# A change to a kernel

A Trainium2 kernel in raw Bass. Each change is traced through the code before it is run; then its result is given, and at the end why.

## The inputs

From the reference program:

~~~python
D_MODEL = 1024
BATCH = 1
SEQ = 512
DEPTH = 2
CHUNK = 64
SB_BLOCK = 128
EPS = 1e-6
GLA_HEADS = 4
GLA_HEAD_K = 64
GLA_HEAD_V = 128
GLA_DK = GLA_HEADS * GLA_HEAD_K
GLA_DV = GLA_HEADS * GLA_HEAD_V
GLA_GATE_RANK = 16
GLA_GATE_NORMALIZER = 16.0
SB_HEADS = 8
SB_HEAD_DIM = 64
SB_D = SB_HEADS * SB_HEAD_DIM
MIX_WIDTH = GLA_DV + SB_D
IN_WIDTH = 2 * GLA_DK + 2 * GLA_DV + GLA_GATE_RANK + 3 * SB_D
CONV_WIDTH = 31
D_FF = -(-8 * D_MODEL // (3 * 256)) * 256
N_EVEN = (DEPTH + 1) // 2
N_ODD = DEPTH // 2
N_MIXERS = 2
HEAD_DIM = 64
V_DIM = 2 * HEAD_DIM
N_HEADS = D_MODEL // V_DIM
QK_WIDTH = N_HEADS * 2 * HEAD_DIM
V_WIDTH = N_HEADS * V_DIM
ROT_DIM = HEAD_DIM // 4
ROPE_THETA = 500000.0
Q_BLOCK = 128
CONV_WIDTH_2 = 3
CONV_DIM = D_MODEL
D_FF_2 = 4 * D_MODEL
N_ATTN = (DEPTH + 1) // 2
N_CONV = DEPTH // 2
_drawn_inputs = setup_inputs
def setup_inputs(seed=0):
    out = dict(first_inputs(seed))
    for name, value in second_inputs(seed + 1).items():
        if name != "x":
            out[name + "_2"] = value
    return out
def setup_inputs(seed=0):
    import zlib
    import numpy as np
    out = dict(_drawn_inputs(seed))
    spreads = {}
    factors = {'hy_sb_q_norm': 4.013,
     'hy_sb_k_norm': 4.421,
     'attn_lambda_q2_2': 7.912,
     'attn_lambda_k2_2': 6.676,
     'attn_subln_g_2': 4.758,
     'norm_mixer_post_2': 3.661,
     'norm_mlp_pre_2': 3.684,
     'norm_mlp_post_2': 3.978,
     'attn_lambda_q1_2': 64.0,
     'attn_lambda_k1_2': 8.0}
    for name, (base, spread) in spreads.items():
        noise = np.random.default_rng([zlib.crc32(name.encode()), seed]).standard_normal(out[name].shape)
        drawn = base * np.exp(spread * noise) if base else spread * noise
        out[name] = __import__('jax').numpy.asarray(drawn.astype(out[name].dtype))
    for name, factor in factors.items():
        out[name] = (out[name] * factor).astype(out[name].dtype)
    return out
~~~

## The kernel

This version passes the check below. Parts that the changes do not touch are left out, as marked.

~~~python
from contextlib import ExitStack
import numpy as np
import concourse.bass as bass
from concourse import mybir
F32 = mybir.dt.float32
F32R = mybir.dt.float32r
ACT = mybir.ActivationFunctionType
ALU = mybir.AluOpType
AX = mybir.AxisListType
P = 128
T = 512
D = 1024
KB = D // P
TB = T // P
EPS = 1e-6
NEG = -1e30
LN_EXP = "natural_log_exp_and_others"
# ... lines 18 to 32 stand in the diff
T_PW1 = T_FF0 + 68
T_PW2 = T_PW1 + 16
T_FF1 = T_PW2 + 8
T_DV = T_FF1 + 68
T_DA = T_DV + 8
# ... lines 38 to 42 left out
NT = T_MLP1 + 64
assert T_SB + 8 == T_WO and NT % RING == 0
_cols = {}
# ... lines 46 to 49 left out
    _cols[_name] = _at
    _at += _n
NVEC = _at
# ... lines 53 to 59 left out
NEXACT = 5 * P
class Tile:
    def __init__(self, n, rounds=0):
        self.n, self.rounds = n, rounds
        self.slot = n % RING
    def plus(self, d):
        return Tile(self.n + d, self.rounds)
    @property
    def count(self):
        return self.rounds * RING + (self.n + 1)
# ... lines 70 to 76 stand in the diff
        def sb(name, shape, dt=F32, where=ctx):
            return where.enter_context(nc.sbuf_tensor(name, shape, dt))
        ps = ctx.enter_context(nc.psum_tensor("ps", [P, 8, 512], F32))
# ... lines 80 to 85 stand in the diff
        vec = sb("vec", [P, NVEC])
        const = sb("const", [P, NCONST])
        exact = sb("exact", [P, NEXACT], F32R)
        sq = sb("sq", [P, 2, T])
        acc = sb("acc", [P, T])
        lnb = sb("lnb", [P, T])
        rrow = sb("rrow", [P, T])
# ... lines 93 to 96 left out
        def cst(name, rows=slice(None), cols=None):
            a, n = _consts[name]
            return const[rows, a:a + (cols or n)]
        def cst_r(name):
            a, n = _consts[name]
            return exact[:, a:a + n]
        def col(name, j=0):
            a = _cols[name] + j
            return vec[:, a:a + 1] if isinstance(a, int) else vec[:, bass.ds(a, 1)]
        def block_of(x, q):
            return x[:, q] if isinstance(q, int) else x[:, bass.ds(q, 1)].rearrange("p a t -> p (a t)")
        def arena(**shapes):
            scope = ExitStack()
            with scope:
                return {k: scope.enter_context(nc.sbuf_tensor(k, [P] + list(v[:-1] if v[-1] is F32R else v),
                                                              F32R if v[-1] is F32R else F32))
                        for k, v in shapes.items()}
        A = {}
        hyb = ExitStack()
        with hyb:
            A["sv"] = sb("sv", [P, TB, T], F32, hyb)
            A.update(arena(glr=(T,), wg2=(256,), la=(TB, 256), gk=(TB, 256), gq=(2, T), wgl=(D, F32R),
                           gv=(TB, T), sr=(4, T), gt=(D,), dec=(2, 8), wgr=(D,), wgh=(D, F32R)))
            A.update(arena(_glr=(T,), _wg2=(256,), _la=(TB, 256), _gk=(TB, 256), _gq=(2, T), _wgl=(D,),
                           _gv=(TB, T), _sr=(4, T), _gt=(D,), _dec=(2, 8), S=(8, 2, P)))
            A.update(arena(sraw=(2, T), ssq=(2, T), srr=(2, T), sqn=(2, T), vp=(TB, P), _pad=(256,),
                           sl=(2, 1280), sp=(2, 1280), spl=(2, 1280, F32R)))
# ... lines 124 to 131 stand in the diff
        A.update(arena(m=(KB, T), mr=(2, T), mh=(2, T), cb=(2, T), cc=(2, T), cx=(2, T), uc=(2, T + 2),
                       cy=(2, T)))
        loaded = [sem(f"weight_loaded{s}") for s in range(RING)]
        whi_ready = sem("whi_ready")
        wlo_ready = sem("wlo_ready")
        tile_done = sem("tile_done")
        evac_done = sem("evac_done")
# ... lines 139 to 141 left out
        yh_ready, y_ready = sem("yh_ready"), sem("y_ready")
        sq_ready, acc_ready = sem("sq_ready"), sem("acc_ready")
        sum_ready = sem("sum_ready")
        colsum_ready = sem("colsum_ready")
        ln_ready, rrow_ready, rcol_ready = sem("ln_ready"), sem("rrow_ready"), sem("rcol_ready")
# ... lines 147 to 151 left out
        S = {}
        def s(name):
            if name not in S:
                S[name] = sem(name)
            return S[name]
        for n in ("exact_ready sb_sph sb_spl wglr_in wglr_hi wglr_lo glr_done glr_evac gate_x gate_abs gate_exp gate_ln la_ready suf_ready "
                  "kd_ready kend_ready dec_ready upd_ready state_ready go_ready gsq_ready gsum_ready "
# ... lines 159 to 165 stand in the diff
            s(n)
        for f in (0, 1):
            for n in ("silu", "hid"):
                s(f"ff{f}_{n}")
            s(f"mlp{f}_hid")
        block = ctx.enter_context(nc.Block())
        SUM = {"hyb": 0, "ff0": 1, "pw": 2, "lnvar": 3, "ff1": 4, "da": 5, "da_post": 6, "mlp0": 7, "mlp0_post": 8,
# ... lines 173 to 176 left out
        ACC, at = {}, 0
# ... lines 178 to 186 left out
        def _(sp):
            for name in CREDITED:
                sp.sem_inc(s(name), CREDIT)
            sp.dma_start(vec[:], vecs).then_inc(small_in[0], 16)
            def x_block(k):
                sp.dma_start(h[:, k], x_t[k * P:(k + 1) * P, :]).then_inc(x_in[k], 16)
            def first_tile(j):
                sp.dma_start(raw[:, j], stream[j]).then_inc(loaded[j], 16)
# ... lines 195 to 201 left out
            sp.dma_start(A["wgr"][:], w_glr).then_inc(s("wglr_in"), 16)
            x_block(4)
            x_block(5)
            first_tile(3)
            x_block(6)
# ... lines 207 to 217 stand in the diff
                else:
                    sp.wait_ge(h_added_pool, LAST_POOL.index(k) + 1)
                sp.dma_start(out_t[k * P:(k + 1) * P, :], h[:, k]).then_inc(stored, 16)
            sp.wait_ge(stored, 16 * KB)
        @block.scalar
        def _(act):
            def split_hi(t):
                if t.n + RING >= NT:
                    return
                a = t.plus(RING)
                act.wait_ge(loaded[a.slot], a.loaded)
                act.wait_ge(tile_done, t.count)
                act.activation(whi[:, a.slot], raw[:, a.slot], ACT.Copy).then_inc(whi_ready, 1)
            def square_block(name, k, src):
                if k < 2 and SUM[name]:
                    act.wait_ge(sum_ready, SUM[name])
# ... lines 234 to 236 left out
                act.activation(sq[:, k % 2], src, ACT.Square).then_inc(sq_ready, 1)
            def pre_block(name, k):
                act.activation(xh[:, k], h[:, k], ACT.Copy, scale=col("pre", 8 * PRE[name] + k)).then_inc(xh_ready, 1)
                square_block(name, k, h[:, k])
            def inv_rms(name, n, preload=True, bank=4, out=None):
                if preload:
                    act.preload_act_table_set(LN_EXP)
                act.wait_ge(sum_ready, SUM[name] + 1)
                if SUM[name]:
                    act.wait_ge(rrow_ready, SUM[name])
                act.activation(lnb[:], ps[:, bank], ACT.Ln, scale=1.0 / n, bias=EPS).then_inc(ln_ready, 1)
                act.wait_ge(ln_ready, SUM[name] + 1)
                act.activation(rrow[:] if out is None else out, lnb[:], ACT.Exp, scale=-0.5).then_inc(rrow_ready, 1)
# ... lines 250 to 303 left out
            act.activation(A["dec"][:], ps[:, 6, 0:16].rearrange("p (j n) -> p j n", j=2), ACT.Exp,
                           scale=1.0 / 16).then_inc(s("dec_ready"), 1)
# ... lines 306 to 319 left out
            def gla_rms(hh):
# ... lines 321 to 325 left out
                act.activation(A["S"][:, 2 * hh:2 * hh + 2].rearrange("p a j v -> p (a j v)"), lnb[:], ACT.Exp,
                               scale=-0.5).then_inc(s("grr_ready"), 1)
# ... lines 328 to 332 left out
            def rms_qk(p, c):
# ... lines 334 to 342 left out
                act.activation(A["srr"][:, c], lnb[:], ACT.Exp, scale=-0.5,
                               bias=float(-np.log(8.0)) if c == 0 else 0.0).then_inc(s("sb_rr"), 1)
# ... lines 345 to 397 left out
            def swiglu(f, t0, following):
                name = f"ff{f}"
                inv_rms(name, D)
                def up(g, i):
                    for u in (0, 1):
                        tg = Tile(t0 + 2 * u, g * 6 + i)
                        act.wait_ge(evac_done, tg.count)
                        act.activation(A["ts"][:, u], A["tg"][:, u], ACT.Silu).then_inc(s(name + "_silu"), 1)
                        split_hi(tg)
                        done = g * 8 + i * 2 + (u + 1)
                        act.wait_ge(s(name + "_hid"), done)
                        act.activation(block_of(yh, i * 2 + u), A["th"][:, u],
                                       ACT.Copy).then_inc(yh_ready, 1)
                        split_hi(tg.plus(1))
                with act.Fori(0, 2) as g:
                    with act.Fori(0, 4) as i:
                        up(g, i)
                    for k in range(KB):
                        split_hi(Tile(t0 + 16 + k, g * 6))
                with act.Fori(0, 3) as i:
                    up(2, i)
                for k in range(KB):
# ... lines 420 to 460 stand in the diff
            act.preload_act_table_set(LN_EXP)
            for j in range(3):
                if j == 2:
                    act.wait_ge(s("lam_s"), 1)
                    act.activation(lamt[:, 1], ps[:, 2, 0:2], ACT.Exp).then_inc(s("lam_e"), 1)
# ... lines 466 to 470 left out
            def head_pair(i, before, fill):
                def exps(e, u):
                    n, p, kv = 4 * e + u, u % 2, (u + 1) * P
                    act.wait_ge(s("da_max"), i * 8 + (n + 1))
                    for c in (0, 1):
                        act.activation(A["ex"][:, p, c, 0:kv], ps[:, 2 + 2 * p + c, 0:kv], ACT.Exp,
                                       bias=A["nm"][:, p, c:c + 1], accum_out=A["sm"][:, p, c:c + 1])\
                           .then_inc(s("da_exp"), 1)
                def copy_T(e, u):
                    n, kv, at = 4 * e + u, (u + 1) * P, P * u * (u + 1) // 2
                    act.wait_ge(s("da_T"), i * 8 + (n + 1))
                    act.activation(A["aT"][:, at:at + kv], ps[:, 6, 0:kv], ACT.Copy).then_inc(s("da_aT"), 1)
# ... lines 483 to 565 left out
        def _(dve):
            def split_lo(t):
                if t.n + RING >= NT:
                    return
                a = t.plus(RING)
                dve.wait_ge(whi_ready, a.count)
                dve.tensor_tensor(wlo[:, a.slot], raw[:, a.slot], whi[:, a.slot].bitcast(F32), ALU.subtract)\
                   .then_inc(wlo_ready, 1)
# ... lines 574 to 577 left out
            def scaled(dst, t, bank):
                dve.wait_ge(tile_done, t.count)
                dve.tensor_tensor(dst, ps[:, bank], rrow[:], ALU.mult).then_inc(evac_done, 1)
# ... lines 581 to 678 left out
                        dve.tensor_copy(A["S"][:, n, j], upd).then_inc(s("state_ready"), 1)
                    else:
                        dve.wait_ge(s("state_ready"), 2 * (n - 1) + j + 1)
                        dve.scalar_tensor_tensor(A["S"][:, n, j], A["S"][:, n - 1, j], A["dec"][:, j, n:n + 1], upd,
                                                 ALU.mult, ALU.add).then_inc(s("state_ready"), 1)
# ... lines 684 to 709 left out
                dve.scalar_tensor_tensor(A["sp"][:, hh], flat[:, b * 512:b * 512 + 1280], 0.0, A["sl"][:, hh],
                                         ALU.max, ALU.add).then_inc(s("sb_sp"), 1)
# ... lines 712 to 758 left out
            def swiglu(f, t0, following):
                name = f"ff{f}"
                dve.wait_ge(rrow_ready, SUM[name] + 1)
                def up(g, i):
                    for u in (0, 1):
# ... lines 764 to 768 left out
                        done = g * 8 + i * 2 + (u + 1)
                        dve.wait_ge(s(name + "_silu"), done)
                        dve.wait_ge(evac_done, tu.count)
                        dve.tensor_tensor(A["th"][:, u], A["ts"][:, u], A["tu"][:, u], ALU.mult)\
                           .then_inc(s(name + "_hid"), 1)
                        dve.wait_ge(yh_ready, g * 8 + i * 2 + (yh0 + u + 1))
                        at = bass.ds(i * 2 + u, 1)
                        dve.wait_ge(s(name + "_hid"), done)
                        dve.tensor_tensor(yl[:, at].rearrange("p a t -> p (a t)"), A["th"][:, u],
                                          yh[:, at].rearrange("p a t -> p (a t)").bitcast(F32), ALU.subtract)\
                           .then_inc(y_ready, 1)
# ... lines 780 to 786 left out
                with dve.Fori(0, 3) as i:
                    up(2, i)
                for k in range(KB):
                    add_to_h(Tile(t0 + 60 + k), k, following)
# ... lines 791 to 866 stand in the diff
            for k in range(KB):
                add_to_h(Tile(T_PW2 + k), k, "ff1", "b_pw2")
            swiglu(1, T_FF1, "da")
            a = _cols["lam"]
            dve.tensor_tensor(lamt[:, 0], vec[:, a:a + 4:2], vec[:, a + 1:a + 4:2], ALU.mult).then_inc(s("lam_p"), 1)
# ... lines 872 to 876 left out
            dve.wait_ge(rrow_ready, SUM["da"] + 1)
            dve.wait_ge(rcol_ready, 2)
            for r in range(2):
# ... lines 880 to 882 left out
                dve.wait_ge(tile_done, T_DV + 4 * r + 4)
                for t in range(TB):
                    dve.tensor_scalar(A["dv"][:, t, 512 * r:512 * r + 512], ps[:, 4 * (1 - r) + t], rcol[:, t:t + 1], None,
                                      ALU.mult).then_inc(evac_done, 1)
# ... lines 887 to 901 left out
            def head_pair(i, before, fill):
# ... lines 903 to 907 left out
                def combine(e, u):
                    n, p, kv = 4 * e + u, u % 2, (u + 1) * P
                    done = i * 8 + (n + 1)
# ... lines 911 to 971 left out
            def mlp(f, t0):
# ... lines 973 to 975 left out
                def up(g, i):
                    for j in range(4):
# ... lines 978 to 984 left out
                        done = g * 8 + i * 4 + (j + 1)
                        dve.wait_ge(s(name + "_hid"), done)
                        dve.wait_ge(yh_ready, g * 8 + i * 4 + (yh0 + j + 1))
                        at = bass.ds(i * 4 + j, 1)
# ... lines 989 to 1010 left out
            with dve.Fori(0, 2) as i:
                for u in range(4):
# ... lines 1013 to 1020 left out
                    at = i * 16 + 4 * u
# ... lines 1022 to 1047 left out
        def _(pool):
            def sum_squares(name):
                for k in range(KB - (name in BY_PE)):
                    pool.wait_ge(sq_ready, (SUM[name] - (SUM[name] > 3)) * KB + k + 1)
                    if k == 0:
                        if SUM[name]:
                            pool.wait_ge(sum_ready, SUM[name])
                            pool.wait_ge(acc_ready, ACC[name])
                        pool.tensor_copy(acc[:], sq[:, 0]).then_inc(acc_ready, 1)
                    else:
                        pool.wait_ge(acc_ready, ACC[name] + k)
                        pool.tensor_tensor(acc[:], acc[:], sq[:, k % 2], ALU.add).then_inc(acc_ready, 1)
            for p in range(SB_PAIRS):
                if p == 0:
                    pool.wait_ge(evac_done, T_SB)
# ... lines 1063 to 1065 left out
                for hh in (0, 1):
                    pool.wait_ge(s("sb_sp"), 2 * p + hh + 1)
                    for r in (0, 512, 896, 1024):
                        last = pool.tensor_tensor(A["sp"][:, hh, r:r + P], A["sp"][:, hh, r:r + P], cst("mask_sb"),
                                                  ALU.mult)
# ... lines 1071 to 1095 stand in the diff
                if not isinstance(pair, int) or pair:
                    pool.wait_ge(s("da_o"), pair * 2 + (e - 1) + CREDIT)
                pool.wait_ge(evac_done, T_DA)
                pool.tensor_copy(A["vh"][:, e], A["dv"][:, :, bass.ds(pair * 256 + e * 128, P)])\
                    .then_inc(s("da_vh"), 1)
            def rotated(pair, e, c):
                done = pair * 4 + (2 * e + c + 1)
                if not isinstance(pair, int) or pair:
                    pool.wait_ge(s("da_s"), pair * 8 + (4 * e - 4))
                pool.wait_ge(evac_done, done + T_DA)
                pool.tensor_tensor(A["dq"][:, e, c], A["draw"][:, c], cst("cos"), ALU.mult).then_inc(s("da_rc"), 1)
                pool.wait_ge(s("da_rc"), done)
                pool.wait_ge(s("da_shs"), done)
                pool.tensor_tensor(A["dq"][:, e, c], A["dq"][:, e, c], A["dsh"][:, c], ALU.add)\
                    .then_inc(s("da_qn"), 1)
# ... lines 1111 to 1124 left out
        def _(pe):
# ... lines 1126 to 1131 left out
            def tile(t, bank, hi, lo, ready=None, base=0, blocks=KB, free=None):
                pe.wait_ge(wlo_ready, t.count)
                if free is None:
                    if t.n >= RING:
                        pe.wait_ge(evac_done, t.count - RING)
                else:
                    pe.wait_ge(evac_done, free)
                w_h = whi[:, t.slot].rearrange("p (k n) -> p k n", k=KB)
                w_l = wlo[:, t.slot].rearrange("p (k n) -> p k n", k=KB)
                for k in range(blocks):
                    if ready is not None:
                        pe.wait_ge(ready, base + (k + 1))
                    mm = passes(ps[:, bank], w_h[:, k], w_l[:, k], hi[:, k], lo[:, k], k == 0, k == blocks - 1)
                mm.then_inc(tile_done, 1)
# ... lines 1146 to 1158 left out
            def wide(t, j, rows, cols, bank=0, free=None):
# ... lines 1160 to 1170 left out
                mm.then_inc(tile_done, 1)
            def row_sum(name, bank=4):
                if name in BY_PE:
                    pe.wait_ge(acc_ready, ACC[name] + KB - 1)
                    pe.matmul(ps[:, bank], cst("ones"), acc[:], start=True, stop=False)
                    pe.wait_ge(sq_ready, (SUM[name] - (SUM[name] > 3) + 1) * KB)
# ... lines 1177 to 1180 left out
                mm.then_inc(sum_ready, 1)
            def col_sum(name, bank=5):
                last_by_pe = name in BY_PE
                pe.wait_ge(acc_ready, ACC[name] + (KB - 1 if last_by_pe else ADDS[name]))
                if last_by_pe:
                    pe.wait_ge(sq_ready, (SUM[name] - (SUM[name] > 3) + 1) * KB)
                for tb in range(TB):
                    tok = slice(tb * P, (tb + 1) * P)
                    mm = pe.matmul(ps[:, bank, tb:tb + 1], acc[:, tok], cst("ones", cols=1), start=True,
                                   stop=not last_by_pe)
                    if last_by_pe:
                        mm = pe.matmul(ps[:, bank, tb:tb + 1], sq[:, 1, tok], cst("ones", cols=1), start=False, stop=True)
                mm.then_inc(colsum_ready, 1)
            def keep_clock(n):
                for _ in range(n):
                    pe.matmul(ps[:, 7], cst_r("ident"), exact[:, 0:T], start=True, stop=True)
            def first_round(t0, tiles, hi, lo, hi_ready, ready, base, name=None, tail=0):
                if name:
                    keep_clock(15)
                pe.wait_ge(wlo_ready, t0.plus(tiles - 1).count)
                pe.wait_ge(evac_done, t0.count - 1)
                w_h = [whi[:, j].rearrange("p (k n) -> p k n", k=KB) for j in range(tiles)]
                w_l = [wlo[:, j].rearrange("p (k n) -> p k n", k=KB) for j in range(tiles)]
                pe.wait_ge(hi_ready, base + 1)
                for j in range(tiles):
                    pe.matmul(ps[:, j], w_h[j][:, 0], hi[:, 0], start=True, stop=False)
                    pe.matmul(ps[:, j], w_l[j][:, 0], hi[:, 0], start=False, stop=False)
                pe.wait_ge(ready, base + 1)
                for j in range(tiles):
                    pe.matmul(ps[:, j], w_h[j][:, 0], lo[:, 0], start=False, stop=False)
                for k in range(1, KB - 1 - tail):
                    pe.wait_ge(ready, base + (k + 1))
                    for j in range(tiles):
                        passes(ps[:, j], w_h[j][:, k], w_l[j][:, k], hi[:, k], lo[:, k], False, False)
                for j in range(tiles):
                    for k in range(KB - 1 - tail, KB):
                        if j == 0:
                            pe.wait_ge(ready, base + (k + 1))
                        mm = passes(ps[:, j], w_h[j][:, k], w_l[j][:, k], hi[:, k], lo[:, k], False, k == KB - 1)
                    mm.then_inc(tile_done, 1)
                    if name and j == 1:
                        row_sum(name)
# ... lines 1223 to 1413 left out
            def swiglu(f, t0, y0):
# ... lines 1415 to 1425 left out
                with pe.Fori(0, 4) as i:
                    up(Tile(t0 + 24, i))
                down(Tile(t0 + 40), y0 + 8)
                with pe.Fori(0, 3) as i:
# ... lines 1430 to 1470 stand in the diff
            for j in range(4):
                if j == 2:
                    pe.wait_ge(evac_done, T_DV)
                    pe.wait_ge(s("lam_p"), 1)
                    pe.matmul(ps[:, 2, 0:2], cst("ones"), lamt[:, 0], start=True, stop=True).then_inc(s("lam_s"), 1)
# ... lines 1476 to 1480 left out
            pe.wait_ge(rrow_ready, SUM["da"] + 1)
# ... lines 1482 to 1485 left out
            def head_pair(i, before, fill):
                def scores(e, blocks):
                    pe.wait_ge(s("da_qn"), i * 4 + (2 * e + 2) + CREDIT)
                    for u in blocks:
                        n, kv = 4 * e + u, (u + 1) * P
                        if n >= 2:
                            pe.wait_ge(s("da_exp"), i * 16 + 2 * (n - 1) + CREDIT)
# ... lines 1493 to 1513 left out
                def values(e, u):
                    n, at = 4 * e + u, P * u * (u + 1) // 2
# ... lines 1516 to 1594 left out
Y0 = {"ff0": 4, "pw": 26, "ff1": 34, "da": 56, "mlp0": 64, "sc": 96, "mlp1": 104}
# ... lines 1596 to 1602 left out
def _stream(a):
# ... lines 1604 to 1615 left out
    def swiglu(f):
        out, at = [], 0
# ... lines 1618 to 1648 left out
def _vectors(a):
    f = np.zeros((P, NVEC), a["x"].dtype)
    def put(name, v, at=0):
# ... lines 1652 to 1668 left out
    put("sbq", np.tile(a["hy_sb_q_norm"][0], 2))
    put("sbk", np.tile(a["hy_sb_k_norm"][0], 2))
    put("subln", a["attn_subln_g_2"][0])
    f[:, _cols["conv_w"]:_cols["conv_w"] + 24] = a["conv_w_2"][0].reshape(3, KB, P).transpose(2, 1, 0).reshape(P, -1)
# ... lines 1673 to 1678 stand in the diff
    def put(name, v):
        at, n = _consts[name]
        f[:, at:at + n] = v
    put("ident", p == c)
    put("ones", 1.0)
# ... lines 1684 to 1700 left out
def kernel(**inputs):
# ... lines 1702 to 1705 left out
    glr = np.concatenate([w_in[:, 1536:1552], np.zeros((D, P - 16), w_in.dtype)], axis=1)
    arrays = {
        "x_t": np.ascontiguousarray(a["x"][0].T),
        "stream": _stream(a),
        "w_glr": np.ascontiguousarray(_narrow(glr, 0, 0)),
# ... lines 1711 to 1716 stand in the diff
    out_t = nc.dram_tensor("out_t", (D, T), F32, kind="ExternalOutput").ap()
    build(nc, *args, out_t)
    got = run_bass_kernel_spmd(nc, [arrays], core_ids=[0]).results[0]["out_t"]
    return np.ascontiguousarray(np.asarray(got).T)[None]
~~~

## The check

Each version is built for the chip and then run in the instruction-level simulator with its race detector on. The run must end, and the outputs must be finite and agree with the reference within bounds. A version can fail by a data race, a semaphore race, a deadlock, NaN or inf, wrong values, a read of memory that it has not written, or a refusal by the build. The simulator fills memory that was never written with NaN and refuses most reads of bytes that still belong to an earlier tile.

## Change 1, to the kernel above

~~~diff
--- before.py
+++ after.py
@@ -18,15 +18,21 @@
 RING = 4
 FIRST = 3
 TAPS = 31
-TAPS_PE = 6
-TAPS_POOL = 10
+SHIFTS = 4
+TAP_GROUPS = 6
+TAPS_PE = SHIFTS * TAP_GROUPS
+TAPS_OWN = TAPS - TAPS_PE
 PAD = TAPS - 1
+COPY = T + SHIFTS * (TAP_GROUPS - 1)
+TAPW = SHIFTS * TAP_GROUPS * 32
+PIVOT = 2
+CENTERED = 5
 FF_GROUPS = (8, 8, 6)
 MLP_GROUPS = 4
 SB_HEADS, DA_HEADS, GLA_HEADS = 8, 8, 4
 SB_PAIRS = SB_HEADS // 2
 CREDIT = 1
-CREDITED = "da_ln cv_padd da_qn cv_pe da_o da_exp da_aT da_rr da_ot".split()
+CREDITED = "da_ln da_qn da_o da_exp da_aT da_rr da_ot".split()
 LAMBDA_INIT = 0.2
 T_GQ, T_GV, T_GR, T_SV, T_SB, T_WO = 1, 4, 8, 12, 16, 24
 T_FF0 = T_WO + 8
@@ -70,7 +76,7 @@
     @property
     def loaded(self):
         return self.rounds * 16 + 16 * (self.n // RING + 1)
-def build(nc, x_t, stream, w_glr, w_gate, vecs, consts, out_t):
+def build(nc, x_t, stream, w_glr, w_gate, vecs, consts, taps, out_t):
     with ExitStack() as ctx:
         def sem(name):
             return ctx.enter_context(nc.semaphore(name))
@@ -80,6 +86,9 @@
         flat = ps[:].rearrange("p b c -> p (b c)")
         h = sb("h", [P, KB, T])
         xh, xl = sb("xh", [P, KB, T], F32R), sb("xl", [P, KB, T], F32R)
+        early = ExitStack()
+        with early:
+            tapw = sb("tapw", [P, KB, SHIFTS, TAP_GROUPS, 32], F32, early)
         yh, yl = sb("yh", [P, KB, T], F32R), sb("yl", [P, KB, T], F32R)
         raw = sb("raw", [P, RING, D])
         whi, wlo = sb("whi", [P, RING, D], F32R), sb("wlo", [P, RING, D], F32R)
@@ -124,8 +133,7 @@
             A.update(arena(_sraw=(2, T), _ssq=(2, T), _srr=(2, T), _sqn=(2, T), _vp=(TB, P), _pad2=(256,),
                            sph=(2, 1280, F32R)))
         A.update(arena(tg=(2, T), ts=(2, T), tu=(2, T), th=(2, T)))
-        A.update(arena(t1=(2, T), t2=(2, T), t3=(2, T), ub=(2, T + PAD), pr=(4, T), pa=(2, T), odd=(2, T),
-                       dg=(2, TAPS_PE, P), wt=(2, TAPS_PE), cv=(KB, T), mu=(T,)))
+        A.update(arena(t3=(2, T), ub=(2, T + PAD), u4=(3, SHIFTS, COPY), cv=(KB, T), mu=(T,), s1=(T,)))
         A.update(arena(dv=(TB, D), draw=(2, T), dsh=(2, T), dq=(2, 2, T), vh=(2, TB, P), ex=(2, 2, T),
                        da=(2, T), aT=(1280,), dot=(T,), nm=(2, 2), sm=(2, 2), rc=(2, 2),
                        r1=(2, 1)))
@@ -159,7 +167,8 @@
                   "gln_ready grr_ready gt_ready gy_ready silu_r "
                   "sb_sq sb_sum sb_ln sb_rr sb_qn sb_vp sb_z sb_abs sb_exp sb_ln2 sb_sp sb_mask sb_acc sb_w "
                   "sb_o sb_yh sb_yl "
-                  "var_mm cen_sq wt_ready pw_sg pw_u pw_zero dg_ready cv_pe cv_prod cv_padd cv_chain cv_done mu_sum mu_copied cen_ready ln_t ln_s "
+                  "taps_in u4_in0 u4_in1 u4_in2 pw_t1 pw_t2 pw_sg pw_u pw_zero cv_pe cv_chain cv_done piv_sum piv_mm piv_ready cen_ready cen_sq "
+                  "ln_s1 ln_acc mean_mm mean_neg mean_sq ln_var cen_again ln_t ln_s "
                   "lam_p lam_s lam_e lam_ready "
                   "da_sh da_shs da_rc da_qn da_vh da_s da_max da_exp da_rcp da_r1 da_t da_a da_T da_aT da_o da_sq da_sum "
                   "da_ln da_rr da_ot sc_u sc_y sc_zero").split():
@@ -207,11 +216,33 @@
             x_block(7)
             sp.dma_start(const[:], consts).then_inc(small_in[1], 16)
             sp.dma_start(A["wg2"][0:17, :], w_gate).then_inc(small_in[2], 16)
-            with sp.Fori(1, NT // RING) as r:
+            def load(r, j):
+                sp.wait_ge(wlo_ready, r * RING + (j + 1 - RING))
+                sp.dma_start(raw[:, j], stream[bass.ds(r * RING + j, 1)].rearrange("a p c -> (a p) c"))\
+                  .then_inc(loaded[j], 16)
+            def spread(b):
+                arrived = s(f"u4_in{b % 3}")
+                sp.wait_ge(s("pw_u"), b + 1)
+                if b >= 3:
+                    sp.wait_ge(s("cv_pe"), 4 * (b - 2))
+                for d in range(SHIFTS):
+                    for i in range(4):
+                        sp.dma_start(A["u4"][32 * d:32 * d + 32, b % 3, i], A["ub"][32 * i:32 * i + 32, b % 2, d:d + COPY])\
+                          .then_inc(arrived, 16)
+            with sp.Fori(1, (T_PW1 + 8) // RING) as r:
                 for j in range(RING):
-                    sp.wait_ge(wlo_ready, r * RING + (j + 1 - RING))
-                    sp.dma_start(raw[:, j], stream[bass.ds(r * RING + j, 1)].rearrange("a p c -> (a p) c"))\
-                      .then_inc(loaded[j], 16)
+                    load(r, j)
+            sp.wait_ge(tile_done, T_PW1)
+            sp.dma_start(tapw[:], taps.rearrange("p (b i m c) -> p b i m c", b=KB, i=SHIFTS, m=TAP_GROUPS))\
+              .then_inc(s("taps_in"), 16)
+            for b in range(KB):
+                n = T_PW1 + 8 + 2 * b
+                load(n // RING, n % RING)
+                load(n // RING, n % RING + 1)
+                spread(b)
+            with sp.Fori((T_PW1 + 24) // RING, NT // RING) as r:
+                for j in range(RING):
+                    load(r, j)
             for k in range(KB):
                 if k in LAST_DVE:
                     sp.wait_ge(h_added, 8 * 3 + LAST_DVE.index(k) + 1)
@@ -420,41 +451,41 @@
                     down_tile(Tile(t0 + 60 + k), k, following)
             swiglu(0, T_FF0, "pw")
             inv_rms("pw", D)
-            with act.Fori(0, 4) as i:
-                act.preload_act_table_set("sigmoid_and_others")
-                for u in (0, 1):
-                    split_hi(Tile(T_PW1 + 2 * u, i))
-                    t = Tile(T_PW1 + 2 * u + 1, i)
-                    act.wait_ge(evac_done, t.count)
-                    act.activation(A["t3"][:, u], A["t2"][:, u], ACT.Sigmoid,
-                                   bias=vec[:, bass.ds(i * 2 + (_cols["b_pw1"] + 8 + u), 1)]).then_inc(s("pw_sg"), 1)
-                    split_hi(t)
-                    act.wait_ge(s("pw_u"), i * 2 + (u + 1))
-                    adds = TAPS_POOL - 1
-                    for m in range(TAPS_POOL):
-                        k = TAPS_PE + m
-                        free = max(m - 4, 1) if m >= 4 else 0
-                        act.wait_ge(s("cv_padd"), i * (2 * adds) + (u * adds + free) + CREDIT)
-                        act.activation(A["pr"][:, (u * TAPS_POOL + m) % 4], A["ub"][:, u, k:k + T], ACT.Copy,
-                                       scale=vec[:, bass.ds(i * (2 * TAPS) + (_cols["w_dw"] + u * TAPS + k), 1)])\
-                           .then_inc(s("cv_prod"), 1)
-            act.preload_act_table_set(LN_EXP)
-            for k in range(KB):
+            act.preload_act_table_set("sigmoid_and_others")
+            def cen_square(k):
                 act.wait_ge(s("cen_ready"), k + 1)
                 if k >= 2:
-                    act.wait_ge(s("var_mm"), k - 1)
+                    act.wait_ge(s("ln_acc"), max(k - 2, 1))
                 else:
                     act.wait_ge(sum_ready, SUM["lnvar"])
                 act.activation(sq[:, k % 2], A["cv"][:, k], ACT.Square).then_inc(s("cen_sq"), 1)
-            inv_rms("lnvar", D, preload=False)
+            for b in range(KB):
+                split_hi(Tile(T_PW1 + 2 * b))
+                t = Tile(T_PW1 + 2 * b + 1)
+                act.wait_ge(s("pw_t2"), b + 1)
+                if b >= 2:
+                    act.wait_ge(s("pw_u"), b - 1)
+                act.activation(A["t3"][:, b % 2], ps[:, t.slot], ACT.Sigmoid, bias=col("b_pw1", 8 + b))\
+                   .then_inc(s("pw_sg"), 1)
+                split_hi(t)
+                for k in {5: (0, 1), 6: (2, 3), 7: (4,)}.get(b, ()):
+                    cen_square(k)
+            act.preload_act_table_set(LN_EXP)
+            for k in range(CENTERED, KB):
+                cen_square(k)
+            act.wait_ge(s("ln_var"), 1)
+            act.wait_ge(rrow_ready, SUM["lnvar"])
+            act.activation(lnb[:], A["t3"][:, 0], ACT.Ln, bias=EPS).then_inc(ln_ready, 1)
+            act.wait_ge(ln_ready, SUM["lnvar"] + 1)
+            act.activation(rrow[:], lnb[:], ACT.Exp, scale=-0.5).then_inc(rrow_ready, 1)
             for k in range(KB):
                 act.wait_ge(s("ln_t"), k + 1)
                 if k >= 2:
                     act.wait_ge(y_ready, Y0["pw"] + k - 1)
-                act.activation(A["t2"][:, k % 2], A["t1"][:, k % 2], ACT.Silu, bias=col("ln_b", k))\
+                act.activation(A["u4"][:, 1, k % 2, 0:T], A["u4"][:, 0, k % 2, 0:T], ACT.Silu, bias=col("ln_b", k))\
                    .then_inc(s("ln_s"), 1)
                 act.wait_ge(s("ln_s"), k + 1)
-                act.activation(yh[:, k], A["t2"][:, k % 2], ACT.Copy).then_inc(yh_ready, 1)
+                act.activation(yh[:, k], A["u4"][:, 1, k % 2, 0:T], ACT.Copy).then_inc(yh_ready, 1)
             for k in range(KB):
                 down_tile(Tile(T_PW2 + k), k, "ff1")
             swiglu(1, T_FF1, "da")
@@ -791,76 +822,140 @@
             swiglu(0, T_FF0, "pw")
             dve.memset(A["ub"][:, :, 0:PAD], 0.0).then_inc(s("pw_zero"), 1)
             dve.wait_ge(rrow_ready, SUM["pw"] + 1)
-            first_own = TAPS_PE + TAPS_POOL
-            own = TAPS - first_own
-            steps = own + 2
-            def gated(i, u):
-                ta = Tile(T_PW1 + 2 * u, i)
-                scaled(A["t1"][:, u], ta, ta.slot)
-                split_lo(ta)
-                scaled(A["t2"][:, u], ta.plus(1), ta.slot + 1)
-                dve.wait_ge(s("pw_sg"), i * 2 + (u + 1))
-                dve.wait_ge(evac_done, ta.count)
+            def take_value(b):
+                t = Tile(T_PW1 + 2 * b)
+                dve.wait_ge(tile_done, t.count)
+                dve.tensor_tensor(ps[:, t.slot], ps[:, t.slot], rrow[:], ALU.mult).then_inc(s("pw_t1"), 1)
+                split_lo(t)
+            def take_gate(b):
+                t = Tile(T_PW1 + 2 * b + 1)
+                dve.wait_ge(tile_done, t.count)
+                dve.tensor_tensor(ps[:, t.slot], ps[:, t.slot], rrow[:], ALU.mult).then_inc(s("pw_t2"), 1)
+            def gated(b):
+                t = Tile(T_PW1 + 2 * b)
+                dve.wait_ge(s("pw_sg"), b + 1)
+                dve.wait_ge(s("pw_t1"), b + 1)
                 dve.wait_ge(s("pw_zero"), 1)
-                dve.scalar_tensor_tensor(A["ub"][:, u, PAD:], A["t1"][:, u],
-                                         vec[:, bass.ds(i * 2 + (_cols["b_pw1"] + u), 1)], A["t3"][:, u],
+                if b >= 2:
+                    dve.wait_ge(s(f"u4_in{(b - 2) % 3}"), 16 * SHIFTS * 4 * ((b - 2) // 3 + 1))
+                    dve.wait_ge(s("cv_chain"), TAPS_OWN * (b - 1))
+                dve.scalar_tensor_tensor(A["ub"][:, b % 2, PAD:], ps[:, t.slot], col("b_pw1", b), A["t3"][:, b % 2],
                                          ALU.add, ALU.mult).then_inc(s("pw_u"), 1)
-                split_lo(ta.plus(1))
-            def own_taps(i, u):
-                cvb, at = block_of(A["cv"], i * 2 + u), i * (2 * steps) + u * steps
-                dve.wait_ge(s("pw_u"), i * 2 + (u + 1))
-                for n in range(own):
-                    k, chain = first_own + n, A["odd"][:, u] if n % 2 else cvb
-                    tap = vec[:, bass.ds(i * (2 * TAPS) + (_cols["w_dw"] + u * TAPS + k), 1)]
+                dve.wait_ge(s("pw_u"), b + 1)
+                dve.sem_inc(evac_done, 2)
+                split_lo(t.plus(1))
+            def own_taps(b, n0, n1):
+                for n in range(n0, n1):
+                    k, cvb = TAPS_PE + n, A["cv"][:, b]
+                    u, tap = A["ub"][:, b % 2, k:k + T], col("w_dw", b * TAPS + k)
                     if n == 0:
-                        dve.tensor_scalar(chain, A["ub"][:, u, k:k + T], tap,
-                                          vec[:, bass.ds(i * 2 + (_cols["b_dw"] + u), 1)], ALU.mult, ALU.add)\
-                           .then_inc(s("cv_chain"), 1)
-                    elif n == 1:
-                        dve.tensor_scalar(chain, A["ub"][:, u, k:k + T], tap, None, ALU.mult)\
-                           .then_inc(s("cv_chain"), 1)
+                        dve.wait_ge(s("pw_u"), b + 1)
+                        if b < CENTERED:
+                            op = dve.tensor_scalar(cvb, u, tap, None, ALU.mult)
+                        else:
+                            dve.wait_ge(s("piv_ready"), 1)
+                            op = dve.scalar_tensor_tensor(cvb, u, tap, A["mu"][:], ALU.mult, ALU.add)
                     else:
-                        dve.wait_ge(s("cv_chain"), at + (n - 1))
-                        dve.scalar_tensor_tensor(chain, A["ub"][:, u, k:k + T], tap, chain, ALU.mult, ALU.add)\
-                           .then_inc(s("cv_chain"), 1)
-            def join_taps(i, u):
-                cvb, at, done = block_of(A["cv"], i * 2 + u), i * (2 * steps) + u * steps, i * 2 + (u + 1)
-                dve.wait_ge(s("cv_chain"), at + own)
-                dve.wait_ge(s("cv_pe"), done + CREDIT)
-                dve.tensor_tensor(cvb, ps[:, 5 + u], cvb, ALU.add).then_inc(s("cv_chain"), 1)
-                dve.wait_ge(s("cv_padd"), done * (TAPS_POOL - 1) + CREDIT)
-                dve.tensor_tensor(A["odd"][:, u], A["pa"][:, u], A["odd"][:, u], ALU.add).then_inc(s("cv_chain"), 1)
-                dve.wait_ge(s("cv_chain"), at + steps)
-                dve.tensor_tensor(cvb, A["odd"][:, u], cvb, ALU.add).then_inc(s("cv_done"), 1)
-            gated(0, 0)
-            with dve.Fori(0, 3) as i:
-                own_taps(i, 0)
-                gated(i, 1)
-                join_taps(i, 0)
-                own_taps(i, 1)
-                gated(i + 1, 0)
-                join_taps(i, 1)
-            own_taps(3, 0)
-            gated(3, 1)
-            join_taps(3, 0)
-            own_taps(3, 1)
-            join_taps(3, 1)
-            dve.wait_ge(s("mu_sum"), 1)
-            dve.wait_ge(s("cv_done"), KB)
-            dve.tensor_scalar(A["mu"][:], ps[:, 7], 1.0 / D, None, ALU.mult).then_inc(s("mu_copied"), 1)
-            dve.wait_ge(s("mu_copied"), 1)
-            for k in range(KB):
-                dve.tensor_tensor(A["cv"][:, k], A["cv"][:, k], A["mu"][:], ALU.subtract).then_inc(s("cen_ready"), 1)
-            dve.wait_ge(rrow_ready, SUM["lnvar"] + 1)
+                        dve.wait_ge(s("cv_chain"), TAPS_OWN * b + n)
+                        op = dve.scalar_tensor_tensor(cvb, u, tap, cvb, ALU.mult, ALU.add)
+                    op.then_inc(s("cv_chain"), 1)
+            def join(b):
+                dve.wait_ge(s("cv_chain"), TAPS_OWN * (b + 1))
+                dve.wait_ge(s("cv_pe"), 4 * (b + 1))
+                dve.scalar_tensor_tensor(A["cv"][:, b], ps[:, 5 + b % 2], col("b_dw", b), A["cv"][:, b], ALU.add, ALU.add)\
+                   .then_inc(s("cv_done" if b < CENTERED else "cen_ready"), 1)
+            def pivot_sum():
+                dve.wait_ge(s("cv_done"), PIVOT)
+                dve.tensor_tensor(A["s1"][:], A["cv"][:, 0], A["cv"][:, 1], ALU.add).then_inc(s("piv_sum"), 1)
+            def pivot():
+                dve.wait_ge(s("piv_mm"), 1)
+                dve.tensor_scalar(A["mu"][:], ps[:, 7], -1.0 / (PIVOT * P), None, ALU.mult).then_inc(s("piv_ready"), 1)
+            def center(k):
+                dve.wait_ge(s("piv_ready"), 1)
+                dve.wait_ge(s("cv_done"), k + 1)
+                dve.tensor_tensor(A["cv"][:, k], A["cv"][:, k], A["mu"][:], ALU.add).then_inc(s("cen_ready"), 1)
+            def sum_values(k):
+                dve.wait_ge(s("cen_ready"), k + 1)
+                if k == 1:
+                    dve.wait_ge(s("piv_mm"), 1)
+                    dve.tensor_tensor(A["s1"][:], A["cv"][:, 0], A["cv"][:, 1], ALU.add).then_inc(s("ln_s1"), 1)
+                else:
+                    dve.wait_ge(s("ln_s1"), k - 1)
+                    dve.tensor_tensor(A["s1"][:], A["s1"][:], A["cv"][:, k], ALU.add).then_inc(s("ln_s1"), 1)
+            def sum_cen_squares(k):
+                dve.wait_ge(s("cen_sq"), k + 1)
+                if k == 1:
+                    dve.wait_ge(sum_ready, SUM["lnvar"])
+                    dve.tensor_tensor(acc[:], sq[:, 0], sq[:, 1], ALU.add).then_inc(s("ln_acc"), 1)
+                else:
+                    dve.wait_ge(s("ln_acc"), k - 1)
+                    dve.tensor_tensor(acc[:], acc[:], sq[:, k % 2], ALU.add).then_inc(s("ln_acc"), 1)
+            for b in range(KB):
+                take_value(b)
+                if b >= 3:
+                    join(b - 3)
+                if b == 4:
+                    pivot_sum()
+                if b == 5:
+                    pivot()
+                if b:
+                    own_taps(b - 1, 0, 3)
+                take_gate(b)
+                if b:
+                    own_taps(b - 1, 3, 4)
+                gated(b)
+                if b:
+                    own_taps(b - 1, 4, TAPS_OWN)
+                if b == 5:
+                    center(0)
+                    center(1)
+                    sum_values(1)
+                if b == 6:
+                    center(2)
+                    sum_cen_squares(1)
+                    center(3)
+                    sum_values(2)
+                    sum_values(3)
+                if b == 7:
+                    center(4)
+                    sum_cen_squares(2)
+                    sum_values(4)
+                    sum_cen_squares(3)
+            own_taps(7, 0, TAPS_OWN)
+            join(5)
+            sum_cen_squares(4)
+            sum_values(5)
+            sum_cen_squares(5)
+            join(6)
+            sum_values(6)
+            sum_cen_squares(6)
+            join(7)
+            dve.wait_ge(s("mean_mm"), 1)
+            dve.tensor_scalar(A["mu"][:], ps[:, 7], -1.0 / D, None, ALU.mult).then_inc(s("mean_neg"), 1)
+            dve.wait_ge(s("mean_neg"), 1)
+            dve.tensor_tensor(A["t3"][:, 1], A["mu"][:], A["mu"][:], ALU.mult).then_inc(s("mean_sq"), 1)
+            dve.wait_ge(s("mean_sq"), 1)
+            dve.wait_ge(sum_ready, SUM["lnvar"] + 1)
+            dve.scalar_tensor_tensor(A["t3"][:, 0], ps[:, 4], 1.0 / D, A["t3"][:, 1], ALU.mult, ALU.subtract)\
+               .then_inc(s("ln_var"), 1)
+            def center_again(k):
+                dve.tensor_tensor(A["cv"][:, k], A["cv"][:, k], A["mu"][:], ALU.add).then_inc(s("cen_again"), 1)
             def ln_lo(k):
                 dve.wait_ge(yh_ready, Y0["pw"] + k + 1)
-                dve.tensor_tensor(yl[:, k], A["t2"][:, k % 2], yh[:, k].bitcast(F32), ALU.subtract).then_inc(y_ready, 1)
+                dve.tensor_tensor(yl[:, k], A["u4"][:, 1, k % 2, 0:T], yh[:, k].bitcast(F32), ALU.subtract)\
+                   .then_inc(y_ready, 1)
+            center_again(0)
+            center_again(1)
+            dve.wait_ge(rrow_ready, SUM["lnvar"] + 1)
+            dve.wait_ge(s("cv_pe"), 4 * KB)
             for k in range(KB):
-                dve.wait_ge(s("cen_ready"), k + 1)
+                dve.wait_ge(s("cen_again"), k + 1)
                 if k >= 2:
                     dve.wait_ge(s("ln_s"), k - 1)
-                dve.scalar_tensor_tensor(A["t1"][:, k % 2], A["cv"][:, k], col("ln_g", k), rrow[:], ALU.mult,
+                dve.scalar_tensor_tensor(A["u4"][:, 0, k % 2, 0:T], A["cv"][:, k], col("ln_g", k), rrow[:], ALU.mult,
                                          ALU.mult).then_inc(s("ln_t"), 1)
+                if k + 2 < KB:
+                    center_again(k + 2)
                 if k:
                     ln_lo(k - 1)
             ln_lo(KB - 1)
@@ -1071,25 +1166,6 @@
                     last.then_inc(s("sb_mask"), 1)
             sum_squares("ff0")
             sum_squares("pw")
-            adds, prods = TAPS_POOL - 1, TAPS_POOL
-            def taps(i, u):
-                pool.wait_ge(s("cv_pe"), i * 2 + CREDIT)
-                pool.tensor_copy(A["wt"][:, u], vec[:, bass.ds(i * (2 * TAPS) + (_cols["w_dw"] + u * TAPS), TAPS_PE)])\
-                    .then_inc(s("wt_ready"), 1)
-                pool.wait_ge(s("wt_ready"), i * 2 + (u + 1))
-                shape = [P, TAPS_PE, P]
-                pool.tensor_tensor(A["dg"][:, u], cst("ident").unsqueeze(1).to_broadcast(shape),
-                                   A["wt"][:, u].unsqueeze(2).to_broadcast(shape), ALU.mult)\
-                    .then_inc(s("dg_ready"), 1)
-                for m in range(1, TAPS_POOL):
-                    pool.wait_ge(s("cv_prod"), i * (2 * prods) + (u * prods + m + 1))
-                    pool.wait_ge(s("cv_padd"), i * (2 * adds) + (u * adds + m - 1) + CREDIT)
-                    product = A["pr"][:, (u * prods + m) % 4]
-                    pool.tensor_tensor(A["pa"][:, u], A["pr"][:, u * prods % 4] if m == 1 else A["pa"][:, u],
-                                       product, ALU.add).then_inc(s("cv_padd"), 1)
-            with pool.Fori(0, 4) as i:
-                taps(i, 0)
-                taps(i, 1)
             sum_squares("ff1")
             sum_squares("da")
             def stage(pair, e):
@@ -1430,41 +1506,43 @@
                     up(Tile(t0 + 48, i))
                 down(Tile(t0 + 60), y0 + 16, FF_GROUPS[2])
             swiglu(0, T_FF0, Y0["ff0"])
-            def conv(i, u):
-                pe.wait_ge(s("dg_ready"), i * 2 + (u + 1))
-                pe.wait_ge(s("pw_u"), i * 2 + (u + 1))
-                if u or not isinstance(i, int):
-                    pe.wait_ge(s("cv_done"), i * 2 + (u - 1))
-                for k in range(TAPS_PE):
-                    mm = pe.matmul(ps[:, 5 + u], A["dg"][:, u, k], A["ub"][:, u, k:k + T], start=k == 0,
-                                   stop=k == TAPS_PE - 1)
-                mm.then_inc(s("cv_pe"), 1)
+            def conv(b):
+                pe.wait_ge(s("taps_in"), 16)
+                pe.wait_ge(s(f"u4_in{b % 3}"), 16 * SHIFTS * 4 * (b // 3 + 1))
+                if b >= 2 + CENTERED:
+                    pe.wait_ge(s("cen_ready"), b - 1)
+                elif b >= 2:
+                    pe.wait_ge(s("cv_done"), b - 1)
+                for m in range(TAP_GROUPS):
+                    for i in range(4):
+                        mm = pe.matmul(ps[32 * i:32 * i + 32, 5 + b % 2], tapw[:, b, i, m],
+                                       A["u4"][:, b % 3, i, SHIFTS * m:SHIFTS * m + T], start=m == 0,
+                                       stop=m == TAP_GROUPS - 1)
+                        if m == TAP_GROUPS - 1:
+                            mm.then_inc(s("cv_pe"), 1)
             tile(Tile(T_PW1), 0, xh, xl, x_ready, 8 * PRE["pw"])
             row_sum("pw")
-            tile(Tile(T_PW1 + 1), 1, xh, xl)
-            tile(Tile(T_PW1 + 2), 2, xh, xl)
-            conv(0, 0)
-            tile(Tile(T_PW1 + 3), 3, xh, xl)
-            with pe.Fori(1, 4) as i:
-                tile(Tile(T_PW1, i), 0, xh, xl)
-                conv(i - 1, 1)
-                tile(Tile(T_PW1 + 1, i), 1, xh, xl)
-                tile(Tile(T_PW1 + 2, i), 2, xh, xl)
-                conv(i, 0)
-                tile(Tile(T_PW1 + 3, i), 3, xh, xl)
-            conv(3, 1)
-            for k in range(KB):
-                pe.wait_ge(s("cv_done"), k + 1)
-                mm = pe.matmul(ps[:, 7], cst("ones"), A["cv"][:, k], start=k == 0, stop=k == KB - 1)
-            mm.then_inc(s("mu_sum"), 1)
-            for k in range(KB):
-                pe.wait_ge(s("cen_sq"), k + 1)
-                mm = pe.matmul(ps[:, 4], cst("ones"), sq[:, k % 2], start=k == 0, stop=k == KB - 1)
-                if k < KB - 1:
-                    mm.then_inc(s("var_mm"), 1)
-            mm.then_inc(sum_ready, 1)
-            first_round(Tile(T_PW2), FIRST, yh, yl, yh_ready, y_ready, Y0["pw"])
-            for j in range(FIRST, KB):
+            for n in range(1, 2 * KB):
+                tile(Tile(T_PW1 + n), n % RING, xh, xl)
+                if n == 9:
+                    pe.wait_ge(s("piv_sum"), 1)
+                    pe.matmul(ps[:, 7], cst("ones"), A["s1"][:], start=True, stop=True).then_inc(s("piv_mm"), 1)
+                if n >= 5 and n % 2:
+                    conv((n - 5) // 2)
+            conv(6)
+            conv(7)
+            pe.wait_ge(s("ln_s1"), KB - 2)
+            pe.wait_ge(s("piv_ready"), 1)
+            pe.matmul(ps[:, 7], cst("ones"), A["s1"][:], start=True, stop=False)
+            pe.wait_ge(s("ln_acc"), KB - 2)
+            pe.matmul(ps[:, 4], cst("ones"), acc[:], start=True, stop=False)
+            pe.wait_ge(s("cen_ready"), KB)
+            pe.matmul(ps[:, 7], cst("ones"), A["cv"][:, KB - 1], start=False, stop=True).then_inc(s("mean_mm"), 1)
+            pe.wait_ge(s("cen_sq"), KB)
+            pe.matmul(ps[:, 4], cst("ones"), sq[:, (KB - 1) % 2], start=False, stop=True).then_inc(sum_ready, 1)
+            keep_clock(15)
+            first_round(Tile(T_PW2), RING, yh, yl, yh_ready, y_ready, Y0["pw"], None, 1)
+            for j in range(RING, KB):
                 tile(Tile(T_PW2 + j), j % RING, yh, yl)
             swiglu(1, T_FF1, Y0["ff1"])
             pe.wait_ge(rrow_ready, SUM["ff1"] + 1)
@@ -1673,6 +1751,12 @@
     for n, v in enumerate(("q1", "k1", "q2", "k2")):
         f[:64, _cols["lam"] + n] = a[f"attn_lambda_{v}_2"][0]
     return f
+def _taps(a):
+    w = a["cv_w_dw"][0][:TAPS_PE].reshape(TAP_GROUPS, SHIFTS, KB, SHIFTS, 32)
+    f = np.zeros((SHIFTS, 32, KB, SHIFTS, TAP_GROUPS, 32), w.dtype)
+    for c in range(32):
+        f[:, c, :, :, :, c] = w[:, :, :, :, c].transpose(1, 2, 3, 0)
+    return f.reshape(P, KB * TAPW)
 def _constants():
     f = np.zeros((P, NCONST), np.float32)
     p, c = np.arange(P)[:, None], np.arange(P)[None, :]
@@ -1711,6 +1795,7 @@
         "w_gate": np.ascontiguousarray(np.concatenate([a["hy_w_gate2"][0], a["hy_b_gate"]], axis=0)),
         "vecs": _vectors(a),
         "consts": _constants(),
+        "taps": _taps(a),
     }
     nc = bacc.Bacc("TRN2", target_bir_lowering=False, num_devices=1)
     args = [nc.dram_tensor(n, v.shape, mybir.dt.from_np(v.dtype), kind="ExternalInput").ap() for n, v in arrays.items()]
~~~

### Trace

1. Hunks in order.
 - Constants: TAPS_PE=24, TAPS_OWN=7, COPY=532, TAPW=768, PIVOT=2, CENTERED=5. `cv_padd` and `cv_pe` leave CREDITED.
 - `build` takes `taps`. `tapw` is allocated in the closed scope `early`, before `yh`, `yl`.
 - Arena: `t1,t2,pr,pa,odd,dg,wt` go; `u4` and `s1` come. New semaphores are named.
 - SP: loads are split into 27 rounds, a block loop with `spread`, then the rest.
 - ACT: sigmoid reads PSUM; `cen_square` is spread over the blocks; the variance comes from `t3[:, 0]`.
 - DVE: in-place PSUM scaling, 7 own taps, joins, pivot, sums in `s1` and `acc`, mean from bank 7.
 - Pool: the tap work is removed.
 - PE: `conv` in 32-column tiles into banks 5/6, pivot matmul in bank 7, mean in bank 7, variance in bank 4, `keep_clock(15)`, then `first_round` with 4 tiles.
 - Host: `_taps` and a new input.

2. Space. `tapw` is 8·768·4 = 24576 bytes, over `yh` (16384) and half of `yl` (16384). The new arena is 4096+4336+25536+16384+2048+2048 = 54448 bytes; the old one was 57632. Neither grows the total. Who still uses `yh` when `tapw` lands? SP waits `tile_done` 100, so every ff0 tile has read it. Who writes `yh` next? ACT after `ln_t`, which DVE signals only after `cv_pe` 4·KB. Both ends close.

3. Stream loads. The first loop ends at tile 107, the block loop loads 108+2b and 109+2b (to 123), and the last loop starts at round 31 = tile 124. No gap. Load 108 waits `wlo_ready` 105, the split of tile 104, made by `split_lo(Tile(100))`. The slot is free then.

4. `spread(0)`: 16 DMAs of 16 give 256 on `u4_in0`; `conv(0)` waits 16·4·4·1 = 256. Block 3 waits 512 on the same semaphore, and its DMAs start after `cv_pe` 4. Could two spreads mix on one semaphore? `conv(b)` waited for the whole earlier total before they start, so they cannot. Source columns reach 3+532 = 535 of 542. `gated(2)` rewrites `ub[0]` after `u4_in0` 256 and `cv_chain` 7, so both readers are finished.

5. `conv` operands: `tapw[:, b, i, m]` is 128×32, moving 128×512, output partitions 32i to 32i+31. Four groups share bank 5 or 6 but lie in different quadrants. The Trainium skill's PSUM page says `first_mm` clears only the quadrants written, and groups in different quadrants are independent. Shift and tap: partition 32d+c at column 4m reads tap 4m+d, as `_taps` lays out. Each conv gives 4 on `cv_pe`; `join(0)` waits 4 and `join(7)` 32.

6. Bank reuse: `conv(2)` waits `cv_done` 1, `conv(6)` waits 5 (`join(4)`), and `conv(7)` waits `cen_ready` 6, which is five centerings plus `join(5)`. Correct bank each time.

7. Tile evacuation. Tile 104 waits `evac_done` 101; `gated(0)` raises 100 to 102 after `pw_u` 1. `pw_u` follows the gate's sigmoid, so ACT's PSUM read is covered too. After block 7 the count is 116, what `first_round` at T_PW2 asks (117−1). `wlo_ready` 120 comes from the split at the end of `gated(7)`.

8. Does the order deadlock? b=3: DVE needs tile 106, issued after `conv(0)`, which needs `spread(0)`, which needs only `pw_u` 1. b=4: DVE runs `join(1)` and `pivot_sum` before `take_gate`; PE finishes tile 109 before waiting `piv_sum`. b=5: `pivot` waits `piv_mm`, already reachable. ACT at b=5 squares blocks 0 and 1 after its sigmoid and splits, so DVE reaches `center(0)`. b=7: `cen_square(4)` needs `cen_ready` 5 and `ln_acc` 2; both precede `sum_cen_squares(3)`. No cycle is found.

9. Sums. `ln_s1` gets 6 increments (k=1..6), `ln_acc` 6; PE waits KB−2 = 6 on each. `cen_square(4)` overwrites `sq[0]` after `ln_acc` 2, when block 2's square has been added; `cen_square(7)` overwrites `sq[1]` after 5. The removed `cv_done`/`mu_sum` chain is replaced by `cen_ready` 8 and `mean_mm`. `ps[:, 4]/D` minus the squared pivot-relative mean is the variance. The values are right.

10. Bank 7 at the pivot: PE writes it, DVE reads it in `pivot`, and PE writes again only after `pe.wait_ge(s("piv_ready"), 1)`. That line closes the read against the next write.

11. Bank 7 at the mean. PE ends the group with `mean_mm`. DVE waits `mean_mm` and reads: `dve.tensor_scalar(A["mu"][:], ps[:, 7], -1.0 / D, ...)`, signalling `mean_neg`. What does PE do next on bank 7? It waits `cen_sq` 8, issues the bank 4 matmul, then `keep_clock(15)`, whose body is `pe.matmul(ps[:, 7], cst_r("ident"), exact[:, 0:T], start=True, stop=True)`.
 Is there a wait between? `cen_sq` 8 comes from ACT's `cen_square(7)`, which needs `cen_ready` 8 (`join(7)`) and `ln_acc` 5; all of these precede DVE's read. `mean_neg` is waited on only by DVE. The later waits inside `first_round` come after the fifteen matmuls.

12. Could timing or a shared signal order it? PE's queue goes from the variance matmul straight into bank 7. ACT's square can be complete before the mean matmul ends, so PE may need only the variance matmul before overwriting, while DVE is still streaming 512 columns from PSUM. Semaphores give no edge from the DVE read to the PE write. The Trainium skill says a TensorE write and a VectorE read on one bank and quadrant at once is a collision, and that the hardware does not arbitrate. The old code had no such call here: its `first_round` at T_PW2 passed no name, so the old mean read met no keep-clock write.

13. Remaining places. `center_again(0)` rewrites `cv[0]` after `sum_ready` 4, behind `cen_sq` 8 and the PE read of `cv[7]`. `u4[:, 0]` is reused after `cv_pe` 32. `acc` is read by PE before `sum_ready`, which Pool's ff1 sum waits for. These close.

14. The build, the semaphore counts and the arithmetic appear to hold, with no cycle. The one fault is the unordered pair on bank 7: the DVE mean read against the fifteen `keep_clock` matmuls. It lacks an edge on every schedule, so the race detector is expected to report it before any value comparison.

Verdict before the run: it fails with a data race (chance of passing: 7 in 100).

### Result

The version failed with a data race.

~~~text
PsumBankConflict: PSUM bank conflict (core 0): DVE READ(ps) and the earlier PE WRITE(ps) both use PSUM bank 7, partitions 0-31, and nothing orders them: the earlier instruction is PE instruction #3375 and engine DVE is only synchronized with PE instructions through #3359.
Prior Instruction I-9714 :  PE Matmult out=[dt.float32@ps_set+3584:[[4096, 128], [1, 512]]] in=[dt.float32r@exact_set:[[640, 128], [1, 512]], dt.float32r@exact_set:[[640, 128], [1, 128]]] start_tensor_calc=True stop_tensor_calc=True tile_size=(128, 128) tile_position=(0, 0) 
Current Instruction I-3575 : DVE TensorScalarPtr wait:S[mean_mm]>=1 out=[dt.float32@mu_set:[[512, 128], [1, 512]]] in=[dt.float32@ps_set+3584:[[4096, 128], [1, 512]], -0.0009765625] op0=AluOpType.mult reverse0=False op1=AluOpType.bypass reverse1=False apply_transpose=False is_tensor_scalar_addr=False is_scalar_tensor_tensor=False is_tensor_tensor_scan=False negate_second_output=False  update:S[mean_neg]++1
~~~

## Trying a fix

Steps 11, 12 and 14 found this fault. Prior I-9714 is a `keep_clock` matmul on bank 7; current I-3575 is the DVE mean read, awaiting only `mean_mm`. PE needs a wait on `mean_neg` before `keep_clock(15)`; step 10 shows the matching guard for the pivot.

~~~diff
--- before.py
+++ after.py
@@ -1541,4 +1541,5 @@
             pe.wait_ge(s("cen_sq"), KB)
             pe.matmul(ps[:, 4], cst("ones"), sq[:, (KB - 1) % 2], start=False, stop=True).then_inc(sum_ready, 1)
+            pe.wait_ge(s("mean_neg"), 1)
             keep_clock(15)
             first_round(Tile(T_PW2), RING, yh, yl, yh_ready, y_ready, Y0["pw"], None, 1)
~~~

`mean_neg` rises when the DVE read of bank 7 completes, so all fifteen warming matmuls now come after it. The wait adds no cycle: that read needs `mean_mm`, which PE issues earlier, and the variance matmul still precedes the wait. No count or space changes. The remaining risk is a later fault that the first message hid, in the layer norm's reuse of `u4` and `yh` or in the values; the printed waits appear to cover those. Chance of passing: 88 in 100.

The patched version passed the check.

The run confirms that the wait on `mean_neg` removes the reported conflict and that no second fault shows; the patched version was not run on a chip. The patch cures the fault: the clock matmuls now start only after DVE's mean read completes. It gives up the overlap of that read with the fifteen matmuls, and keeps every part of the change. No other printed place needs the same mending.

## Why change 1 failed

The deciding rule is from the message and the Trainium skill's PSUM page: two engines that use one bank and quadrant need an ordering between them. Before the change, `first_round` at T_PW2 was called without a name, so no clock matmul ran between the mean read and that round. A chip would be harmed: the page says simultaneous access raises `PSUM_COLLISION`, and a clock matmul that lands first replaces the sum with `start=True`.

The trace in hindsight. Steps 11 and 12 decided it: they go through the waits after `mean_mm` on PE's queue and find none that covers the DVE read.

Two false statements. Step 1: "loads are split into 27 rounds"; `Fori(1, (T_PW1 + 8) // RING)` runs 1 to 26, so 26 trips (tiles 4 to 107). Step 8: `spread(0)` "needs only `pw_u` 1"; on SP's queue it stands behind the `tile_done` 100 wait and loads 108 and 109, which wait `wlo_ready` 105 and 106. Those come from the splits in `take_value(0)` and at the end of `gated(0)`, so there is still no cycle.

The patched version keeps the split loads, `spread`, the quadrant convs and the sums, so the doubts closed in steps 2 to 9 raise no failure in the simulator.

To carry over. When a change adds a matmul that writes a PSUM bank, even a filler whose result nobody reads, find the last use of the same bank and quadrants by each other engine, read or write. A wait on the PE queue before the matmul must prove that use complete, directly or through other waits. A later use there by another engine must in the same way be ordered after the matmul.
